# A change to a kernel

A Trainium2 kernel in raw Bass. Each change is traced through the code before it is run; then its result is given, and at the end why.

## The inputs

From the reference program:

~~~python
D_MODEL = 2048
BATCH = 1
SEQ = 128
DEPTH = 2
DEC_BATCH = 1
DEC_SEQ = 128
PAST_LEN = 128
GRID_W = 64
N_MIXERS = 2
NA_HEADS = 16
NA_HEAD_DIM = D_MODEL // NA_HEADS
NA_WIN_ROWS = 8
NA_WIN_COLS = 16
GLA_HEADS = 4
GLA_KEY_DIM = D_MODEL // 2
GLA_VAL_DIM = D_MODEL
GLA_DK = GLA_KEY_DIM // GLA_HEADS
GLA_DV = GLA_VAL_DIM // GLA_HEADS
GLA_GATE_RANK = 16
GLA_GATE_NORM = 16.0
GLA_CHUNK = 64
D_FF = 4 * D_MODEL
ROPE_THETA = 10000.0
EPS = 1e-6
ATTN_Q_BLOCK = 128
N_NA_LAYERS = (DEPTH + 1) // 2
N_GLA_LAYERS = DEPTH // 2
NEG_INF = -1e30
kernel_name = 'hybrid_natten_gla_diffusion_step'
_drawn_inputs = setup_inputs
def setup_inputs(seed: int = 0) -> dict:
    key = jax.random.key(seed)
    ks = jax.random.split(key, 24)
    nrm = lambda k, shape, s: jax.random.normal(k, shape, jnp.float32) * s
    d = D_MODEL
    return {
        'x_prompt': nrm(ks[0], (BATCH, SEQ, d), 1.0),
        'x_sample': nrm(ks[1], (DEC_BATCH, DEC_SEQ, d), 1.0),
        'cache_na_k': nrm(ks[2], (DEC_BATCH, N_NA_LAYERS, NA_HEADS, PAST_LEN, NA_HEAD_DIM), 1.0),
        'cache_na_v': nrm(ks[3], (DEC_BATCH, N_NA_LAYERS, NA_HEADS, PAST_LEN, NA_HEAD_DIM), 1.0),
        'state_gla': nrm(ks[4], (DEC_BATCH, N_GLA_LAYERS, 2, GLA_HEADS, GLA_DK, GLA_DV), 1.0),
        'c': nrm(ks[5], (DEC_BATCH, d), 1.0),
        'c_ctx': nrm(ks[6], (d,), 1.0),
        'w_ada': nrm(ks[7], (DEPTH, d, 6 * d), 0.5 * d ** -0.5),
        'b_ada': nrm(ks[8], (DEPTH, 6 * d), 0.01),
        'norm_g': 1.0 + nrm(ks[9], (DEPTH, 4, d), 0.01),
        'w_qkv_na': nrm(ks[10], (N_NA_LAYERS, d, 3 * d), d ** -0.5),
        'w_o_na': nrm(ks[11], (N_NA_LAYERS, d, d), d ** -0.5),
        'rpb_na': nrm(ks[12], (N_NA_LAYERS, NA_HEADS, 2 * NA_WIN_ROWS - 1, 2 * NA_WIN_COLS - 1), 0.1),
        'w_qkvg_gla': nrm(ks[13], (N_GLA_LAYERS, d, 2 * GLA_KEY_DIM + 2 * GLA_VAL_DIM), d ** -0.5),
        'w_a1_gla': nrm(ks[14], (N_GLA_LAYERS, 2, d, GLA_GATE_RANK), d ** -0.5),
        'w_a2_gla': nrm(ks[15], (N_GLA_LAYERS, 2, GLA_GATE_RANK, GLA_KEY_DIM), GLA_GATE_RANK ** -0.5),
        'b_a_gla': nrm(ks[16], (N_GLA_LAYERS, 2, GLA_KEY_DIM), 0.1),
        'g_head_gla': 1.0 + nrm(ks[17], (N_GLA_LAYERS, GLA_DV), 0.01),
        'w_o_gla': nrm(ks[18], (N_GLA_LAYERS, GLA_VAL_DIM, d), GLA_VAL_DIM ** -0.5),
        'w1_mlp': nrm(ks[19], (DEPTH, d, D_FF), d ** -0.5),
        'w2_mlp': nrm(ks[20], (DEPTH, D_FF, d), D_FF ** -0.5),
    }
def setup_inputs(seed=0):
    import zlib
    import numpy as np
    out = dict(_drawn_inputs(seed))
    spreads = {}
    factors = {'state_gla': 15.741,
     'norm_g': 3.66,
     'rpb_na': 4.019,
     'g_head_gla': 64.0,
     'cache_na_k': 8.0,
     'cache_na_v': 8.0}
    for name, (base, spread) in spreads.items():
        noise = np.random.default_rng([zlib.crc32(name.encode()), seed]).standard_normal(out[name].shape)
        drawn = base * np.exp(spread * noise) if base else spread * noise
        out[name] = __import__('jax').numpy.asarray(drawn.astype(out[name].dtype))
    for name, factor in factors.items():
        out[name] = (out[name] * factor).astype(out[name].dtype)
    return out
~~~

## The kernel

This version passes the check below. Parts that the changes do not touch are left out, as marked.

~~~python
import concourse.bass as bass
from concourse import mybir
from contextlib import ExitStack
import numpy as np
P = 128
D = 2048
KC = D // P
TOK = 128
T2 = 2 * TOK
FF = 4 * D
HID_GROUPS = FF // D
ADA = 6 * D
UNIT_ROWS = 1024
UKC = UNIT_ROWS // P
UC = 256
UNIT = UKC * UC
NA_H = 16
# ... lines 18 to 20 left out
LINE = 2 * GRID_W - 1
N_DR = 3
GLA_H = 4
DK = 256
DV = 512
KEY = GLA_H * DK
# ... lines 27 to 47 left out
    after = [s > t, s < t]
# ... lines 49 to 58 left out
def build_program(nc, x_prompt, x_sample, cache_na_k, cache_na_v, state_gla, c, c_ctx, w_ada, b_ada, norm_g,
# ... lines 60 to 70 left out
    with ctx:
        def sb(name, shape, dt=f32):
            return ctx.enter_context(nc.sbuf_tensor(name, shape, dt))
# ... lines 74 to 80 left out
        SCR = sb("SCR", [P, 3 * KC * T2])
# ... lines 82 to 106 left out
        Y = SCR[:, 2 * S4:3 * S4].rearrange("p (s n) -> p s n", s=2)
        YC = 512
        YN = D // YC
        JUNK = SCR[:, S4:S4 + 2 * YC].rearrange("p (b n) -> p b n", b=2)
# ... lines 111 to 125 left out
        psum = [ctx.enter_context(nc.psum_tensor(f"PS{i}", [P, 512], f32)) for i in range(8)]
        rpb_pad = nc.dram_tensor("rpb_pad", [N_DR, NA_H, LINE], f32, kind="Internal").ap()
        FC = 512
# ... lines 129 to 135 left out
        FIRST_ROWB, FIRST_SELB = psum[7], psum[6]
# ... lines 137 to 169 left out
        block_done = sem("block_done")
        bank_free = sem("bank_free")
# ... lines 172 to 184 left out
        hid_done = sem("hid_done")
        h_ready = sem("h_ready")
        squared, crossed = sem("squared"), sem("crossed")
        SQUARES = [("x", -1, n, b) for n in range(4) for b in range(2)]
        for f in range(4):
            parts = ("y0", "x0", "y1", "x1", "y2", "x2", "g0", "g1", "x3", "g2")
            SQUARES += [(x, f, int(n), b) for x, n in parts for b in range(2) if x == "y" or f < 3]
            SQUARES += [(x, f, 3, b) for b in range(2) for x in "yg" if x == "y" or f < 3]
        SQUARED = {key: number + 1 for number, key in enumerate(SQUARES)}
        sumsq = sem("sumsq")
        std_ready = sem("std_ready")
        x_ready = sem("x_ready")
        xn_ready = sem("xn_ready")
        mod_x = sem("mod_x")
        mod_xs = sem("mod_xs")
        hm_hi = sem("hm_hi")
        MAIN = psum[0:4]
        ROWB = psum[4]
        ROWS_TB = psum[5]
# ... lines 204 to 210 stand in the diff
        GAINY = [x[:, 0:S4].rearrange("p (b n) -> p b n", b=2) for x in (TMP, TMP, SCR, TMP)]
        XJUNK = [x[:, S4 + 4 * YC:S4 + 6 * YC].rearrange("p (b n) -> p b n", b=2) for x in (TMP, TMP, SCR)]
        YG3 = [x[:, S4 + 6 * YC:S4 + 8 * YC].rearrange("p (b n) -> p b n", b=2) for x in (TMP, TMP, SCR, TMP)]
        YJUNK = [x[:, S4:S4 + 2 * YC].rearrange("p (b n) -> p b n", b=2) for x in (TMP, TMP, SCR, TMP)]
        gain_rows = nc.dram_tensor("gain_rows", [4, 2, D], f32, kind="Internal").ap()
        EVAC_INCS = (2, 2, 3, 1)
        gain_ready, gain_turned, gain_row = sem("gain_ready"), sem("gain_turned"), sem("gain_row")
        gain_stored, gain_in, y_gained = sem("gain_stored"), sem("gain_in"), sem("y_gained")
        diag_ready = sem("diag_ready")
        prompt_turned, sample_turned = sem("prompt_turned"), sem("sample_turned")
        prompt_xn, sample_xn = sem("prompt_xn"), sem("sample_xn")
        PLAN_WO0, PLAN_WO, PLAN_V = ((0,), (1,), (), ()), ((0,), (1,), (), ()), ((0, 1), (2, 3), (4, 5), (6, 7))
        PLAN_MLP = ((0,), (1,), (), ())
        def out_units(g, n, a):
            return () if a is None else tuple((g * PU + (a + NB + at), g * GU + (a + SKIP0 + NB + at)) for at in PLAN_MLP[n])
        mod_rows = nc.dram_tensor("mod_rows", [2 * ADA // UC, 2, 2, 4, P], f32, kind="Internal").ap()
        FLUSHES = [(A_QKV0, 32, A_WO0, 0), (32, 40, 40 - SKIP0, FROM0), (40, 64, 64 - SKIP0 - 2 * QU, FROM0 + 2),
                   (64, 80, A_WO1, FROM1), (80, 88, 88 - SKIP, FROM1), (88, A_END, A_MLP1, FROM1 + QUADS1)]
        FLUSH_AT = {(0, 0): 0, (0, 3): 1, (1, 0): 2, (2, 0): 3, (2, 3): 4, (3, 0): 5}
        ROWS = CB[:, 512:1024]
        ROWSUM_T = CB[:, 1024:1024 + P]
        QROW = CB[:, 1152:1152 + UC]
        PICK = [CB[:, 1408 + 32 * b:1440 + 32 * b] for b in range(2)]
        XF = X[:, :, :].rearrange("p b n -> p (b n)")
        QN = QU * UC
        QACC = [XF[:, D + QN * b:D + QN * b + QN] for b in range(2)]
        QTILE = [XF[:, QN * q:QN * q + QN] for q in range(2)]
        x_park = nc.dram_tensor("x_park", [P, 2, D], f32, kind="Internal").ap()
        quad_in = [sem(f"quad_in{q}") for q in range(2)]
        quad_step, quad_summed = sem("quad_step"), sem("quad_summed")
        quad_row, quad_out = sem("quad_row"), sem("quad_out")
        OUT_TILES = (3, 3, 3, 1)
        UP_TILES = KC - sum(OUT_TILES)
        QUAD_SLOT = [k % 2 for k in range(KC)]
        QUAD_BEFORE = [max((p for p in range(k) if QUAD_SLOT[p] == QUAD_SLOT[k]), default=None) for k in range(KC)]
        PER_SLOT = [QUAD_SLOT.count(s) for s in range(2)]
        x_parked, x_back, pick_ready = [sem("x_parked0"), sem("x_parked1")], sem("x_back"), sem("pick_ready")
# ... lines 248 to 253 stand in the diff
            return 4 * f + 2 * b + 1 + pre if f < 3 else 4 * f + b + 1
        def output_base(m):
            return m + 4 * NB * (HID_GROUPS - 1) + 2 * NB
        def evacuated(m0, n, b):
            return m0 * 2 + (4 + 2 * sum(EVAC_INCS[:n]) + EVAC_INCS[n] * (b + 1))
        FIRST_HEADS = 4 * FV
        ORDER = [(x, j) for j in range(NA_H // 2) for x in ("QK" if 2 * j < FIRST_HEADS else "QKV")]
        SLABS = len(ORDER)
        LAST = SLABS - 1
        TAIL = NA_H - 2
        SLAB_OF = {kind: r for r, kind in enumerate(ORDER)}
        HEAD_AT = {h + 2: h for h in range(TAIL)}
        PROBS_AT = {r + 1: h for r, h in HEAD_AT.items()}
        W = 2 * DH
        OQ = SCR[:, 0:S4].rearrange("p (h t) -> p h t", h=NA_H)
        O_HI = HIDF[:, S4:2 * S4].rearrange("p (c t) -> p c t", c=KC)
        O_LO = HIDF[:, 0:S4].rearrange("p (c t) -> p c t", c=KC)
        RING = SCR[:, 2 * S4:3 * S4]
        KR = [RING[:, 512 * j:512 * j + 512].rearrange("p (h t) -> p h t", h=2) for j in range(2)]
# ... lines 273 to 282 left out
        SCORE_B = [psum[5]] * (NA_H - 1) + [psum[4]]
        KEYS_B = [psum[6][:, 0:W]] * (NA_H - 1) + [psum[6][:, W:2 * W]]
        PROBT_B = [psum[6]] * (NA_H - 1) + [psum[7]]
        OUT_B = [psum[7][:, 0:T2]] * (NA_H - 1) + [psum[7][:, T2:2 * T2]]
# ... lines 287 to 300 left out
        def attention_tensor(pe, unit, feature_body, token_body, ada_rows):
            mm, turn = nc.tensor.matmul, nc.tensor.transpose
            def keys(h):
                j, p = h // 2, h % 2
                pe.wait_ge(bank_free, na_evacuated("K", j))
# ... lines 306 to 336 left out
            def outputs(h):
                j, p = h // 2, h % 2
                pe.wait_ge(probt_ready, NA_H if h >= TAIL else h + 1)
                pe.wait_ge(bank_free, na_evacuated("V", j) if h >= FIRST_HEADS else 4 + 2 * M_REST)
# ... lines 341 to 438 left out
        def attention_vector(dve, split_lo, evacuate, halves, quad_tile):
# ... lines 440 to 461 left out
            def evacuate_slab(r):
# ... lines 463 to 465 left out
                elif kind == "K":
# ... lines 467 to 493 left out
        def attention_pool(pool, quad_load):
# ... lines 495 to 502 left out
            pool.wait_ge(bank_free, 4 + 2 * M_REST)
# ... lines 504 to 509 left out
            for h in range(NA_H):
# ... lines 511 to 519 left out
                if h % 2 and h > FIRST_HEADS:
                    pool.wait_ge(bank_free, na_evacuated("V", j))
# ... lines 522 to 550 left out
        LOW_RANK_B = psum[7][0:64, 0:T2]
        Z_B = CUM_B = psum[4]
        QK_B = psum[5]
        AFTER_B = ATT_B = psum[6]
        O_B = psum[7]
        OUT_TB = psum[4:8]
# ... lines 557 to 581 left out
        def gla_tensor(pe, unit, wide_unit, body):
# ... lines 583 to 595 left out
            def turns(n):
# ... lines 597 to 601 left out
                if t == 0:
                    pe.wait_ge(bank_free, slab_evacuated(R_QK + 2 * i + 1))
# ... lines 604 to 641 left out
            def final_state(i, x):
# ... lines 643 to 645 left out
                elif i:
# ... lines 647 to 675 left out
            def between(r):
                n = r - R_ITEM
                i, t = n // 2, n % 2
                def point(p):
# ... lines 680 to 693 left out
                    if p == 1:
                        if t:
                            final_state(i, 2)
                        elif n:
# ... lines 698 to 710 left out
            for i in range(GLA_H):
                first = R_QK + 2 * i
                pe.wait_ge(bank_free, evacuated(M_QKV1 + R_QK, i - 2, 1) if i > 1 else (M_QKV1 + R_QK) * 2 + 2)
                points = [between(first), between(first + 1)]
                for x in range(4):
                    if i == 1 and x == 0:
                        pe.wait_ge(bank_free, (M_QKV1 + R_QK) * 2 + 4)
                    wide_unit(M_QKV1 + R_QK, i, x, FULL(HM), WIDE, lambda x, b: points[x // 2](2 * (x % 2) + b))
            for i in range(len(GATE_INCS)):
                first = R_G + 2 * i
                pe.wait_ge(bank_free, (M_QKV1 + R_G) * 2 + 2 + 2 * i)
# ... lines 722 to 729 left out
        def gla_scalar(act, split_hi):
# ... lines 731 to 756 left out
            def gate_silu(g):
                cols = slice(UC * g, UC * g + UC)
                eg = EG[g % 2]
                act.wait_ge(bank_free, gate_evacuated(g))
# ... lines 761 to 774 left out
            for r in range(R_QK, 3 * D // UC):
# ... lines 776 to 780 left out
                if 0 <= n < ITEMS:
# ... lines 782 to 785 left out
                    elif n:
# ... lines 787 to 808 left out
        def gla_vector(dve, link, split_lo, evacuate):
# ... lines 810 to 848 left out
            def mask(n):
# ... lines 850 to 854 left out
                link(tt(ATTT, ATT_B[:, P:2 * P], ATTSUM[t], ALU.add))
# ... lines 856 to 882 left out
            def evacuate_keys(i):
                m = M_QKV1 + R_QK + 2 * i
                for b in range(2):
                    bank = WIDE[i % 2][b]
                    dve.wait_ge(block_done, m * 2 + b + 7)
                    ts(QKB[i % 2][:, 0, b, :], bank[:, 0:DK], GLA_SCALE, None, ALU.mult)
                    ts(QKB[i % 2][:, 1, b, :], bank[:, DK:2 * DK], 1.0, None, ALU.mult).then_inc(bank_free, EVAC_INCS[i])
            def evacuate_gates(i):
                m = M_QKV1 + R_G + 2 * i
                for b in range(2):
                    dve.wait_ge(block_done, m * 2 + b + 7)
                    ts(GG[:, b, 2 * UC * i:2 * UC * i + 2 * UC], WIDE[i % 2][b][:, :], 1.0, None, ALU.mult).then_inc(
                        bank_free, GATE_INCS[i])
# ... lines 896 to 938 left out
        def gla_pool(pool):
# ... lines 940 to 966 left out
            def rotate(i):
                pool.wait_ge(bank_free, slab_evacuated(R_QK + 2 * i + 1))
                for x in range(2):
# ... lines 970 to 976 left out
                    link(tt(x2, x2, ROT[1], ALU.add))
                pool.sem_inc(sem("rotated"), 1)
# ... lines 979 to 995 left out
        def _(sp):
            def load_slab(m, w, row, col, after=1):
                for u in range(2):
                    sp.wait_ge(lo_done, (m - after) * 2 + u + 3)
                    src = w[ds(row + u * UNIT_ROWS, UNIT_ROWS), ds(col, UC)].rearrange("(c p) n -> p c n", p=P)
                    sp.dma_start(RAW[:, u, :].rearrange("p (c n) -> p c n", c=UKC), src).then_inc(raw_in[u], 16)
            def load_ada(a, layer, col):
                for u in range(2):
                    sp.wait_ge(ada0_used if u == 0 else ada_done, a + 1)
                    src = w_ada[layer, u * UNIT_ROWS:(u + 1) * UNIT_ROWS, ds(col, UC)] \
                        .rearrange("(c p) n -> p c n", p=P)
                    sp.dma_start(ADW[:, u, :].rearrange("p (c n) -> p c n", c=UKC), src).then_inc(ada_in[u], 16)
# ... lines 1008 to 1013 left out
            def load_out(m0, n, w, row, parts=range(4), ada=None, col=0):
                for x in parts:
                    sp.wait_ge(lo_done, m0 * 2 + (4 * n + x + 1))
                    src = w[ds(row + x * YC, YC), col + YC * n:col + YC * n + YC].rearrange("(c p) n -> p c n", p=P)
                    sp.dma_start(RAW[:, x % 2, :].rearrange("p (c n) -> p c n", c=4), src).then_inc(raw_in[x % 2], 16)
# ... lines 1019 to 1021 left out
            def load_first(t, v):
                j, shift = t // 2, t % 2
                col = (1 - shift) * D + FC * j
                if t:
                    sp.wait_ge(first_used, 4 * (t - 1) + v + 1)
                src = w_ada[0, 4 * P * v:4 * P * (v + 1), col:col + FC].rearrange("(c p) n -> p c n", p=P)
                sp.dma_start(FIRST[v], src).then_inc(first_in[v], 16)
            def load_first_weights(q):
# ... lines 1030 to 1032 left out
                src = wq0[FC * j:FC * j + FC, col:col + FC].rearrange("(c p) n -> p c n", p=P)
                sp.dma_start(RAW[:, u, :].rearrange("p (c n) -> p c n", c=FG), src).then_inc(raw_in[u], 16)
            sp.sem_inc(raw_in[0], 16 * M_QKV0)
            sp.sem_inc(raw_in[1], 16 * M_QKV0)
# ... lines 1037 to 1056 left out
            for u, v in enumerate(EARLY):
                sp.wait_ge(first_used, 4 * 7 + v + 1)
                src = wq0[u * UNIT_ROWS:(u + 1) * UNIT_ROWS, ds(na_column(*ORDER[0]), UC)].rearrange("(c p) n -> p c n", p=P)
                sp.dma_start(EARLY_RAW[u].rearrange("p (c n) -> p c n", c=UKC), src).then_inc(first_in[v], 16)
# ... lines 1061 to 1096 left out
            for h in range(GLA_H):
                for x in range(4):
                    sp.wait_ge(lo_done, (M_QKV1 + R_QK) * 2 + (4 * h + x + 1))
                    dst = RAW[:, x % 2, :].rearrange("p (c n) -> p c n", c=4)
                    for j, arrived in enumerate((raw_in, key_in)):
                        src = wq1[x * YC:x * YC + YC, KEY * j + DK * h:KEY * j + DK * h + DK].rearrange(
                            "(c p) n -> p c n", p=P)
                        sp.dma_start(dst[:, :, DK * j:DK * j + DK], src).then_inc(arrived[x % 2], 16)
# ... lines 1105 to 1114 left out
            for q in range(8):
                s, cols = q // 4, slice(YC * (q % 4), YC * (q % 4) + YC)
# ... lines 1117 to 1120 left out
        def _(pe):
            mm = nc.tensor.matmul
            pe.sem_inc(unit0_used, 2 + M_QKV0)
            pe.sem_inc(block_done, 4 + 2 * M_QKV0)
            pe.sem_inc(ada0_used, 1 + A_QKV0)
            pe.sem_inc(ada_done, 1 + A_QKV0)
            pe.sem_inc(quad_summed, 1)
            def unit(m, s, u, passes, quarter=None, between=None):
# ... lines 1129 to 1133 left out
                if quarter:
                    for part in range(2):
                        quarter(2 * u + part)
                        for number, body in enumerate(passes):
                            if part == 0 and number and number == low_from:
                                pe.wait_ge(lo_done, m * 2 + u + 3)
                            for b in range(2):
                                if u == 0 and part == 0 and number == 0:
                                    pe.wait_ge(bank_free, m * 2 + b + 1)
# ... lines 1143 to 1145 left out
                                if number == low_from and part and u:
                                    end.then_inc(block_done, 1)
                                elif number == low_from and part and b:
                                    end.then_inc(unit0_used, 1)
                    return
                for b in range(2):
                    if u == 0:
                        pe.wait_ge(bank_free, m * 2 + b + 1)
# ... lines 1154 to 1160 left out
                    if u == 1:
                        end.then_inc(block_done, 1)
                    elif b == 1:
# ... lines 1164 to 1219 left out
            def modulated(f):
                def wait():
                    pe.wait_ge(mod_x, 4 * f + 4)
                    pe.wait_ge(mod_xs, 4 * f + 4)
                return wait
            def out_half(n, x, b, act, banks=YB):
                hi = WHI[:, x, :].rearrange("p (c n) -> p c n", c=4)
                lo = WLO[:, x, :].rearrange("p (c n) -> p c n", c=4)
                bank = banks[n % 2][b][:, :]
# ... lines 1229 to 1235 left out
            def out_unit(m0, n, x, act, banks=YB, after=None):
                pe.wait_ge(lo_done, m0 * 2 + (4 * n + x + 3))
                for b in range(2):
                    end = out_half(n, x, b, act, banks)
                    if x % 2:
                        end.then_inc(block_done, 1)
                    elif b:
# ... lines 1243 to 1245 left out
            def turn_gain(m0, f):
                pe.wait_ge(gain_ready, f + 1)
                pe.wait_ge(bank_free, m0 * 2 + 4)
                mm(GAIN_TB[0:2 * KC, 0:P], GAIN[:, :, :].rearrange("p k b -> p (k b)"), IDENT, start=True,
                   stop=True).then_inc(gain_turned, 1)
            def out_slab(m0, n, act, waits, between, f=None, banks=YB):
                pe.wait_ge(bank_free, evacuated(m0, n - 2, 1) if n > 1 else m0 * 2 + 2)
# ... lines 1253 to 1255 left out
                for x in range(4):
                    waits(x)
                    out_unit(m0, n, x, act, banks)
                    if f is not None and n == 1 and x == 0:
                        turn_gain(m0, f)
                    between(n, x)
                    if f is not None and n == 0 and x == 2:
                        turn_rows(FLUSH_AT[f, n])
            def last_slab(m0, act, waits, between, f):
                n = YN - 1
                for x in range(4):
                    waits(x)
                    pe.wait_ge(lo_done, m0 * 2 + (4 * n + x + 3))
                    end = out_half(n, x, 0, act)
                    if x == 3:
                        end.then_inc(block_done, 1)
                    between(n, x)
                for x in range(4):
                    end = out_half(n, x, 1, act)
                    if x % 2:
                        end.then_inc(block_done, 1 if x == 1 else 2)
                    else:
                        end.then_inc(unit0_used, 1)
# ... lines 1279 to 1285 stand in the diff
                        ada_rows(first + plan[n][x // 2])
                return between
            def turn_first():
                pe.wait_ge(diag_ready, 1)
                for g in range(4):
                    banks, used = (MAIN[g % 2], MAIN[2 + g % 2]), (prompt_xn, sample_xn)
                    for b, (bank, done, turned) in enumerate(zip(banks, used, (prompt_turned, sample_turned))):
                        if g >= 2:
                            pe.wait_ge(done, g - 1)
                        turn_quarter(bank, b, g).then_inc(turned, 1)
            def turn_quarter(bank, b, g):
                for j in range(4):
                    k = 4 * g + j
                    end = mm(bank[:, P * j:P * j + P], X[:, b, P * k:P * k + P], DIAG[:, b, :], start=True, stop=True)
                return end
            def turn_stream(f, b, quarters):
                banks, used, turned = ((PROMPT_TB, mod_x, prompt_turned), (SAMPLE_TB, mod_xs, sample_turned))[b]
                for g in quarters:
                    if g == 0:
# ... lines 1305 to 1316 stand in the diff
            rows = (P, ADA_BLOCKS, ADA_BLOCKS, 2 * KC)
            off = 0
            for a, n in enumerate(rows):
                end = nc.tensor.transpose(psum[7][:, off:off + n], SMALL[0:n, a, :], IDENT[0:n, 0:n])
                off += n
            end.then_inc(sem("small_turned"), 1)
            pe.wait_ge(sem("ones_set"), 3)
            pe.wait_ge(sem("cond_ready"), 1)
            pe.wait_ge(sem("cond_copied"), 1)
            def first_rows(t, v):
                pe.wait_ge(first_in[v], 16 * (t + 1))
                if v == 0 and t:
                    pe.wait_ge(first_copied, t)
                for j in range(4):
                    end = mm(FIRST_ROWB[32 * j:32 * j + 32, :], CS[:, 4 * v + j, :], FIRST[v][:, j, :],
                             start=(v == 0), stop=(v == 3))
                end.then_inc(first_used, 1)
            def first_select(t):
                pe.wait_ge(first_copied, t + 1)
                if t:
# ... lines 1337 to 1342 left out
            def first_unit(q):
# ... lines 1344 to 1347 left out
                for b in range(2):
                    bank = psum[2 * v + b][:, :]
# ... lines 1350 to 1357 left out
                else:
                    end.then_inc(block_done, 2)
# ... lines 1360 to 1377 left out
            def na_between(n, x):
# ... lines 1379 to 1381 left out
                if n == 0 and x == 1:
                    pe.wait_ge(bank_free, M_WO0 * 2 + 4)
# ... lines 1384 to 1431 left out
        def _(act):
            actv = nc.scalar.activation
            def split_hi(m, s, n=UNIT, units=range(2), keys=0):
                for u in units:
# ... lines 1436 to 1440 left out
                    else:
                        act.wait_ge(block_done, m * 2 + 2)
# ... lines 1443 to 1473 left out
                    actv(HID[:, ds(i * 4 + (2 * s + b), 1), 0:T2].rearrange("p o t -> p (o t)"), RELU[:, b, :],
                         ACT.Copy).then_inc(hid_hi, 1)
            def step(m, s, ada=None, hidden=None, prefetch=True):
                if prefetch:
                    split_hi(m + 1, 1 - s)
                if ada is not None:
                    ada_row(ada[0])
                if hidden is not None:
                    round_hidden(*hidden)
                if ada is not None:
                    store_row(*ada)
            def square(x, f, n, b):
                at = SQUARED[x, f, n, b]
                row = {"x": XX, "y": YY, "g": GG2}[x]
                junk = JUNK if f < 0 else YJUNK[f]
                if at > 2:
                    act.wait_ge(squared, at - 2)
                if x == "x":
                    if f in (0, 1):
# ... lines 1493 to 1499 stand in the diff
                actv(junk[:, at % 2, :], src, ACT.Square, accum_out=ACC[:, row, b, n:n + 1]).then_inc(squared, 1)
            def out_squares(m0, f, n):
                for b in range(2):
                    act.wait_ge(bank_free, evacuated(m0, n, b))
                    square("y", f, n, b)
            def more_squares(f, parts):
                if f is not None and f < 3:
                    for x, n in parts:
# ... lines 1508 to 1514 stand in the diff
            def out_slab(m0, n, ada=(), f=None, last=False, keys=0):
                m = m0 + 2 * n
                if n == 0 and f is not None:
                    fetch_rows(FLUSH_AT[f, 0])
                split_hi(m + 1, 1)
                if n and (f, n) in FLUSH_AT:
                    fetch_rows(FLUSH_AT[f, n])
                if f is not None and n:
                    out_squares(m0, f, n - 1)
                for a, at in ada[:1]:
                    ada_row(a)
                    store_row(a, at)
                if n == 0 and f == 0:
                    quad_store(0, QUAD_UNITS[0], QUAD0_BANK)
                if f is not None and n == YN - 1:
                    more_squares(f, ("x2", "g0", "g1", "x3", "g2"))
                    return
                if not last:
                    split_hi(m + 2, 0, UNIT, range(2), keys)
                for a, at in ada[1:]:
                    ada_row(a)
                    store_row(a, at)
                if 0 < n < YN - 1:
                    more_squares(f, (("x0",), ("x1",))[n - 1])
            def start_squares():
                for n in range(YN):
                    for b in range(2):
                        square("x", -1, n, b)
                norm_std(0, STD, SUMS[:, XX, :])
            def norm_std(r, std, sums):
                act.wait_ge(sumsq, r + 1)
                actv(std, sums, ACT.Sqrt, bias=EPSC[:, :], scale=1.0 / D).then_inc(std_ready, 1)
            def stream_stds(f, b):
                norm_std(norm_number(f, b, 0), STD[:, b:b + 1], SUMS[:, YY, b:b + 1])
                if f < 3:
# ... lines 1550 to 1556 stand in the diff
                               scale=GAIN[:, k, 0:1])
                end.then_inc(mod_x, 1)
            def finish_stage(m0, f, layer=0, j=0):
                actv(GS[:, 22 + f:23 + f], EPSC[:, :], ACT.Sqrt)
                last_squares(m0, f, 0)
                stream_stds(f, 0)
                if f < 3:
                    split_hi(m0 + 2 * YN, 0)
# ... lines 1565 to 1574 stand in the diff
                    modulated_hi(f + 1, 0)
                    modulate(f + 1, shift, 3)
                    for g in range(1, 4):
                        modulated_hi(f + 1, g)
            def modulate_group(f, shift, g):
                act.wait_ge(xn_ready, 4 * f + g + 1)
                for k in range(4 * g, 4 * g + 4):
                    end = actv(SQ[:, k, 0:TOK], SQ[:, k, 0:TOK], ACT.Identity,
                               bias=MODT[:, shift + k, 0:1], scale=GAIN[:, k, 0:1])
                end.then_inc(mod_x, 1)
                modulated_hi(f, g)
            def modulated_hi(f, g):
                act.wait_ge(mod_x, 4 * f + g + 1)
                act.wait_ge(mod_xs, 4 * f + g + 1)
                actv(HM[:, 4 * g:4 * g + 4, 0:T2], SQ[:, 4 * g:4 * g + 4, :], ACT.Copy).then_inc(hm_hi, 1)
            act.wait_ge(sem("ones_set"), 3)
            act.wait_ge(sem("small_turned"), 1)
            actv(NGT[:, :], psum[7][:, 0:P], ACT.Copy).then_inc(sem("gains_ready"), 1)
            actv(BT[:, :], psum[7][:, P:P + 2 * ADA_BLOCKS], ACT.Copy).then_inc(sem("biases_ready"), 1)
            actv(CC, psum[7][:, P + 2 * ADA_BLOCKS:P + 2 * ADA_BLOCKS + 2 * KC], ACT.Copy).then_inc(
# ... lines 1595 to 1603 left out
            act.sem_inc(row_ready, A_QKV0)
            act.sem_inc(quad_row, 1)
            act.sem_inc(quad_out, 16)
            act.sem_inc(hi_done, 2 * M_QKV0)
# ... lines 1608 to 1625 left out
            for u, v in enumerate(EARLY):
# ... lines 1627 to 1629 left out
                else:
                    act.wait_ge(block_done, M_REST * 2 + 2)
                actv(WHI[:, 2 * (M_REST % 2) + u, :], EARLY_RAW[u], ACT.Copy).then_inc(hi_done, 1)
                act.sem_inc(raw_in[u], 16)
# ... lines 1634 to 1666 left out
        def _(dve):
# ... lines 1668 to 1675 left out
            dve.sem_inc(lo_done, 2 + 2 * M_QKV0)
            dve.sem_inc(bank_free, 2 * M_REST)
            dve.sem_inc(hid_done, 2)
            dve.sem_inc(quad_step, 1)
# ... lines 1680 to 1688 left out
                                     AX.X).then_inc(rows_summed, 1)
            def add_biases(i):
                first, end = 2 * FLUSHES[i][0], 2 * FLUSHES[i][1]
                dve.wait_ge(rows_turned, i + 1)
                tt(MODT[:, first:end, :], ROWS_TB[:, 0:2 * (end - first)].rearrange("p (k b) -> p k b", b=2),
                   BT[:, first:end].unsqueeze(2).broadcast_to([P, end - first, 2]), ALU.add).then_inc(mod_done, 1)
                dve.wait_ge(mod_done, i + 1)
            def evacuate(m, s, how):
                for b in range(2):
                    dve.wait_ge(block_done, m * 2 + b + 5)
                    how(MAIN[2 * s + b], b).then_inc(bank_free, 1)
            def halves(dst, bank):
                return nc.vector.reduce_sum(dst, bank.rearrange("p (h t) -> p t h", h=2), AX.X)
            def to_blocks(dst, first):
                return lambda i, s: lambda bank, b: halves(
                    dst[:, ds(i * 4 + (first + 2 * s + b), 1), :].rearrange("p o t -> p (o t)"), bank)
            def to_tokens(dst, col):
                return lambda i, s: lambda bank, b: ts(
                    dst[:, b, ds(i * (2 * UC) + (col + s * UC), UC)], bank[:, 0:UC], 1.0, None, ALU.mult)
            def store_gain(f):
# ... lines 1709 to 1719 stand in the diff
                if f in (0, 1):
                    dve.wait_ge(x_back, 32 + 16 * f)
                if n:
                    dve.wait_ge(crossed, at - 2)
                nc.vector.scalar_tensor_tensor(XJUNK[f][:, b, :], gained(f, b, n), 1.0, X[:, b, YC * n:YC * n + YC], ALU.mult,
                                               ALU.mult, accum_out=ACC[:, XG, b, n:n + 1]).then_inc(crossed, 1)
            def quad_tile(q, k, slot, at):
                dve.wait_ge(quad_in[slot], q * (32 * PER_SLOT[slot]) + (at * 32 + 32))
                if isinstance(k, int) and k == 0:
                    dve.wait_ge(quad_summed, q + 1)
                    for b in range(2):
                        end = ts(QACC[b], QTILE[slot], CS[:, 0, b:b + 1], None, ALU.mult)
                else:
                    dve.wait_ge(quad_step, q * KC + (k + 1))
                    for b in range(2):
                        scale = CS[:, ds(k, 1), b:b + 1].rearrange("p o n -> p (o n)")
                        end = nc.vector.scalar_tensor_tensor(QACC[b], QTILE[slot], scale, QACC[b], ALU.mult, ALU.add)
                end.then_inc(quad_step, 1)
            def quad_out_tile(q, n, x):
# ... lines 1739 to 1741 left out
            def out_slab(m0, n, add, f=None, last=False, dst=Y, banks=YB, quad=None):
# ... lines 1743 to 1767 left out
                for b in range(2):
                    evacuate_out(m, n, b, add, dst, banks, b + 7)
            def evacuate_out(m, n, b, add, dst, banks, ends):
                bank, y = banks[n % 2][b][:, :], dst[:, b, YC * n:YC * n + YC]
                dve.wait_ge(block_done, m * 2 + ends)
                if add:
                    end = tt(y, bank, y, ALU.add)
                else:
                    end = ts(y, bank, 1.0, None, ALU.mult)
                end.then_inc(bank_free, EVAC_INCS[n])
            def rstd(r, dst, std=STD):
                dve.wait_ge(std_ready, r + 1)
                link(nc.vector.reciprocal(dst, std))
            def diag(b):
                ts(DIAG[:, b, :], IDENT, XR[:, b:b + 1], None, ALU.mult).then_inc(diag_ready, 1)
            def gain(layer, norm, mod, plus):
                first = ADA_BLOCKS * layer + KC * mod
                ng = NGT[:, (4 * layer + norm) * KC:(4 * layer + norm + 1) * KC]
                link(ts(GAIN[:, :, :], MODT[:, first:first + KC, :], plus, None, ALU.add))
                link(tt(GAIN[:, :, :], GAIN[:, :, :],
                        ng.unsqueeze(2).broadcast_to([P, KC, 2]), ALU.mult))
            def gain_post(f, layer, norm, mod):
                gain(layer, norm, mod, 0.0)
                dve.sem_inc(gain_ready, 1)
            def residual(f, n, b):
                dve.wait_ge(y_gained, 8 * f + 2 * n + b + 1)
                if f == 3:
                    dve.wait_ge(x_back, 64)
                x = X[:, b, YC * n:YC * n + YC]
                nc.vector.scalar_tensor_tensor(x, gained(f, b, n), YR[:, b:b + 1], x, ALU.mult, ALU.add).then_inc(
# ... lines 1798 to 1805 stand in the diff
                    dve.wait_ge(squared, SQUARED["y", f, n, b])
                    nc.vector.reduce_sum(SUMS[:, YY, s], ACC[:, YY, b], AX.X).then_inc(sumsq, 1)
                    rstd(norm_number(f, b, 0), YR[:, s], STD[:, s])
                    return
                cross(f, n, b)
                dve.wait_ge(squared, SQUARED["g", f, n, b])
                dve.wait_ge(crossed, 8 * f + 7 + b)
                nc.vector.reduce_sum(SUMS[:, :, b], ACC[:, :, b], AX.X).then_inc(sumsq, 1)
                dve.wait_ge(sumsq, norm_number(f, b, 0) + 1)
                link(ts(TWICE[:, s], SUMS[:, XG, s], 2.0, None, ALU.mult))
                rstd(norm_number(f, b, 0), YR[:, s], STD[:, s])
                stt = nc.vector.scalar_tensor_tensor
                link(stt(SUM1[:, s], SUMS[:, GG2, s], YR[:, s], TWICE[:, s], ALU.mult, ALU.add))
                link(stt(SUM2[:, s], SUM1[:, s], YR[:, s], SUMS[:, XX, s], ALU.mult, ALU.add))
                ts(XSUM[:, s], SUM2[:, s], 0.0, None, ALU.max).then_inc(sumsq, 1)
                residual(f, 0, b)
                rstd(norm_number(f, b, 1), XR[:, s], STD[:, s])
                diag(b)
            def both_norms(f, m0, add, layer, norm, mod):
                flush = FLUSH_AT.get((f, YN - 1))
                stream_norm(m0, f, 0, add)
                if flush is not None:
                    add_biases(flush)
                gain(layer, norm, mod, 1.0)
                dve.sem_inc(sem("pre_gain"), 1)
                residual(f, 1, 0)
                split_lo(m0 + 2 * YN, 0, UNIT, (0,))
                residual(f, 2, 0)
                residual(f, 3, 0)
                split_lo(m0 + 2 * YN, 0, UNIT, (1,))
                stream_norm(m0, f, 1, add)
# ... lines 1837 to 1843 stand in the diff
                    for k in range(4 * g, 4 * g + 4):
                        at = P * (k % 4)
# ... lines 1846 to 1856 stand in the diff
                             ALU.mult, ALU.add)
                end.then_inc(mod_xs, 1)
            def modulated_lo(f, g):
                q = slice(4 * g, 4 * g + 4)
                dve.wait_ge(hm_hi, 4 * f + g + 1)
                tt(HM[:, q, T2:2 * T2], SQ[:, q, :], HM[:, q, 0:T2].bitcast(f32), ALU.subtract).then_inc(h_ready, 1)
            dve.wait_ge(sem("cond_exp"), 1)
            link(nc.vector.memset(CS[:, :, :], 0.0))
            link(ts(CE, CE, 1.0, None, ALU.add))
            link(nc.vector.reciprocal(CE, CE))
            tt(CS[:, :, 0:2], CC.rearrange("p (s c) -> p c s", s=2), CE.rearrange("p (s c) -> p c s", s=2),
               ALU.mult).then_inc(sem("cond_ready"), 1)
            dve.wait_ge(squared, 8)
            nc.vector.reduce_sum(SUMS[:, XX, :], ACC[:, XX], AX.X).then_inc(sumsq, 1)
            rstd(0, XR)
            for b in range(2):
                end = ts(DIAG[:, b, :], IDENT, XR[:, b:b + 1], None, ALU.mult)
            end.then_inc(diag_ready, 1)
            for g in range(4):
                dve.wait_ge(sample_turned, g + 1)
# ... lines 1877 to 1881 left out
            def first_modt(t):
                j, shift = t // 2, t % 2
                first = (1 - shift) * KC + FG * j
                at = 2 * FG * (t % 2)
                dve.wait_ge(first_sel, t + 1)
                tt(MODT[:, first:first + FG, :], FIRST_SELB[:, at:at + 2 * FG].rearrange("p (b s) -> p b s", b=FG),
                   BT[:, first:first + FG].unsqueeze(2).broadcast_to([P, FG, 2]), ALU.add).then_inc(first_mod, 1)
# ... lines 1889 to 1892 left out
            for j in range(4):
                first_modt(2 * j)
                q = slice(FG * j, FG * j + FG)
                link(ts(GAIN[:, q, :], MODT[:, KC + FG * j:KC + FG * j + FG, :], 1.0, None, ALU.add))
# ... lines 1897 to 1900 left out
                dve.sem_inc(xn_ready, 1)
                modulate_sample(j, 0)
                modulated_lo(0, j)
                for q in {0: (2, 3), 1: (6,), 2: (), 3: (10, 11)}[j]:
                    first_lo(q)
            def first_values(v):
                for b in range(2):
                    ts(FIRST_V[:, v, b, :], psum[2 * v + b][:, :], 1.0, None, ALU.mult).then_inc(
                        bank_free if v < 2 else first_out, 1)
# ... lines 1910 to 1915 left out
            dve.wait_ge(block_done, 4 + 2 * M_QKV0 + first_last + 1)
# ... lines 1917 to 1920 left out
            dve.wait_ge(block_done, 4 + 2 * M_REST)
# ... lines 1922 to 1940 left out
            def mlp_group(g, layer, m, complete=False, quad=None, add=True):
# ... lines 1942 to 1949 left out
                for n in range(YN):
                    out_slab(g * (4 * NB) + (m + 2 * NB), n, add, 2 * layer + 1 if complete else None,
                             complete and layer and n == YN - 1, quad=quad)
            def hidden_body(g, i, layer, m, quad=None, tiles=()):
                for s in range(2):
# ... lines 1955 to 1960 left out
                    for b in range(2):
                        dve.wait_ge(hid_done, k + b + 1)
                        dve.wait_ge(block_done, slab * 2 + b + 5)
                        halves(RELU[:, b, :], MAIN[2 * s + b]).then_inc(bank_free, 1)
                    for b in range(2):
                        dve.wait_ge(bank_free, slab * 2 + b + 5)
# ... lines 1967 to 1984 left out
            for n in range(YN):
                residual(3, n, 0)
            stream_norm(output_base(M_MLP1), 3, 1, True)
            for n in range(YN):
                residual(3, n, 1)
        @block.gpsimd
        def _(pool):
# ... lines 1992 to 2006 left out
            for qr in range(2):
                for kr in range(2):
                    src = bass.AP(rpb_pad.tensor, (qr + kr) * NA_H * LINE,
                                  [[1, GRID_W], [LINE, NA_H], [1, GRID_W]])
                    pool.dma_start(BIAS[GRID_W * qr:GRID_W * qr + GRID_W, :, GRID_W * kr:GRID_W * kr + GRID_W],
                                   src).then_inc(sem("bias_in"), 16)
            pool.wait_ge(sem("bias_in"), 64)
            pool.wait_ge(sem("window_in"), 16)
            nc.gpsimd.tensor_tensor(BIAS, BIAS, WINM[:, :].unsqueeze(1).broadcast_to([P, NA_H, P]), ALU.add).then_inc(
# ... lines 2016 to 2025 left out
            def quad_load(q, k):
# ... lines 2027 to 2029 left out
                elif q:
# ... lines 2031 to 2102 left out
~~~

## The check

Each version is built for the chip and then run in the instruction-level simulator with its race detector on. The run must end, and the outputs must be finite and agree with the reference within bounds. A version can fail by a data race, a semaphore race, a deadlock, NaN or inf, wrong values, a read of memory that it has not written, or a refusal by the build. The simulator fills memory that was never written with NaN and refuses most reads of bytes that still belong to an earlier tile. The race detector takes semaphore waits and drains, with what follows from them, as order. Queue order serves between TensorE's matmuls and transposes, except in the row-tile case below; on another engine it does not order a compute instruction's write after an earlier compute instruction's read, whatever the distance. It also counts as data races, when nothing orders them, two engines on one PSUM bank and 32-partition quadrant, reads included; two matmuls from different row tiles of one tiling mode into one bank and quadrant; and two Pool instructions in which different Q7 cores both read or both write the same 16 partitions, the cores being counted from each operand's start partition. A wait on an engine's compute instruction covers its earlier compute instructions. Most reads of SBUF or PSUM bytes last written under another tensor's name are refused, padding included.

## Change 1, to the kernel above

~~~diff
--- before.py
+++ after.py
@@ -204,7 +204,7 @@
         YB = [psum[0:2], psum[6:8]]
         WIDE = [psum[0:2], psum[2:4]]
         GAIN_TB = psum[2]
-        PROMPT_TB, SAMPLE_TB = [psum[4], psum[6]], [psum[5], psum[7], psum[2], psum[3]]
+        PROMPT_TB, SAMPLE_TB = [psum[4], psum[6], psum[3]], [psum[5], psum[7], psum[2], psum[3]]
         BETWEEN_ROWB = psum[1]
         QUAD0_BANK = psum[3]
         GAIN_ROW = WINM[0:2 * KC, :]
@@ -248,6 +248,8 @@
         NORM_OF = ((0, 0, 1, 2), (1, 0, 3, 5), (2, 1, 1, 2), (3, 1, 3, 5))
         def rows_stored(a):
             return a * 32 - A_QKV0 * 32
+        def kept(f, n):
+            return f in (0, 2) and n == YN - 1
         def gained(f, b, n):
             return YG3[f][:, b, :] if n == YN - 1 else Y[:, b, YC * n:YC * n + YC]
         def norm_number(f, b, pre):
@@ -1279,7 +1281,7 @@
                     if x == 0 and (f, n) in FLUSH_AT:
                         turn_rows(FLUSH_AT[f, n])
                     if x == 2 and f < 3:
-                        turn_stream(f + 1, 0, range(2))
+                        turn_stream(f + 1, 0, range(1))
             def planned_ada(first, plan):
                 def between(n, x):
                     if first is not None and x % 2 == 0 and x // 2 < len(plan[n]):
@@ -1305,12 +1307,15 @@
                         pe.wait_ge(diag_ready, 2 * f + b)
                     pe.wait_ge(x_ready, 8 * (f - 1) + 4 * b + g + 1)
                     if g >= len(banks):
-                        pe.wait_ge(used, 4 * f + g - 1)
+                        pe.wait_ge(used, 4 * f + (g - len(banks) + 1))
+                    if b and g == 3:
+                        pe.wait_ge(mod_x, 4 * f + 3)
                     turn_quarter(banks[g % len(banks)], b, g).then_inc(turned, 1)
             def turn_rest(f, m0):
-                turn_stream(f, 0, range(2, 4))
+                turn_stream(f, 0, range(1, 3))
                 pe.wait_ge(bank_free, evacuated(m0, YN - 2, 1))
                 ada_rows(BETWEEN[f - 1], BETWEEN_ROWB)
+                turn_stream(f, 0, range(3, 4))
                 turn_stream(f, 1, range(4))
                 pe.wait_ge(row_ready, BETWEEN[f - 1] + 1)
             pe.wait_ge(sem("small_in"), 6 * 16)
@@ -1493,7 +1498,7 @@
                         act.wait_ge(x_back, 32 + 16 * f)
                     src = X[:, b, YC * n:YC * n + YC]
                 elif x == "y":
-                    src = Y[:, b, YC * n:YC * n + YC]
+                    src = YB[n % 2][b][:, :] if kept(f, n) else Y[:, b, YC * n:YC * n + YC]
                 else:
                     src = gained(f, b, n)
                     act.wait_ge(y_gained, 8 * f + 2 * n + b + 1)
@@ -1508,7 +1513,10 @@
                         for b in range(2):
                             square(x, f, int(n), b)
             def last_squares(m0, f, b):
-                act.wait_ge(bank_free, evacuated(m0, YN - 1, b))
+                if kept(f, YN - 1):
+                    act.wait_ge(y_gained, 8 * f + 2 * (YN - 1) + b + 1)
+                else:
+                    act.wait_ge(bank_free, evacuated(m0, YN - 1, b))
                 square("y", f, YN - 1, b)
                 if f < 3:
                     square("g", f, YN - 1, b)
@@ -1550,7 +1558,7 @@
                     norm_std(norm_number(f, b, 1), STD[:, b:b + 1], XSUM[:, b:b + 1])
             def modulate(f, shift, g):
                 act.wait_ge(prompt_turned, 4 * f + g + 1)
-                bank = PROMPT_TB[g % 2]
+                bank = PROMPT_TB[g % 3]
                 for k in range(4 * g, 4 * g + 4):
                     at = P * (k % 4)
                     end = actv(SQ[:, k, 0:TOK], bank[:, at:at + P], ACT.Identity, bias=MODT[:, shift + k, 0:1],
@@ -1565,10 +1573,10 @@
                     shift = ADA_BLOCKS * layer + KC * j
                     act.wait_ge(sem("pre_gain"), f + 1)
                     modulate(f + 1, shift, 0)
-                    modulate(f + 1, shift, 1)
                 last_squares(m0, f, 1)
                 stream_stds(f, 1)
                 if f < 3:
+                    modulate(f + 1, shift, 1)
                     ada_row(BETWEEN[f], False, BETWEEN_ROWB)
                     modulate(f + 1, shift, 2)
                     store_row(BETWEEN[f], BETWEEN[f] + (SKIP if f else SKIP0))
@@ -1709,11 +1717,13 @@
                 dve.wait_ge(gain_turned, f + 1)
                 ts(GAIN_ROW, GAIN_TB[0:2 * KC, 0:P], 1.0, None, ALU.mult).then_inc(gain_row, 1)
             def gain_y(f, n, b):
-                y = Y[:, b, YC * n:YC * n + YC]
+                y = YB[n % 2][b][:, :] if kept(f, n) else Y[:, b, YC * n:YC * n + YC]
                 dve.wait_ge(gain_in, 32 * (f + 1))
                 if n < YN - 1:
                     dve.wait_ge(squared, SQUARED["y", f, n, b])
                 tt(gained(f, b, n), y, GAINY[f][:, b, YC * n:YC * n + YC], ALU.mult).then_inc(y_gained, 1)
+                if kept(f, n):
+                    dve.sem_inc(bank_free, EVAC_INCS[n])
             def cross(f, n, b):
                 at = 8 * f + 2 * n + b + 1
                 dve.wait_ge(y_gained, at)
@@ -1798,8 +1808,11 @@
                     x_ready, 1)
             def stream_norm(m0, f, b, add):
                 n = YN - 1
-                evacuate_out(m0 + 2 * n, n, b, add, Y, YB, (5, 8)[b])
-                dve.wait_ge(bank_free, evacuated(m0, n, b))
+                if kept(f, n):
+                    dve.wait_ge(block_done, (m0 + 2 * n) * 2 + (5, 8)[b])
+                else:
+                    evacuate_out(m0 + 2 * n, n, b, add, Y, YB, (5, 8)[b])
+                    dve.wait_ge(bank_free, evacuated(m0, n, b))
                 gain_y(f, n, b)
                 s = slice(b, b + 1)
                 if f == 3:
@@ -1837,7 +1850,7 @@
                 residual(f, 1, 1)
                 shift = ADA_BLOCKS * layer + KC * (mod - 1)
                 for g in range(4):
-                    if g + 2 < YN:
+                    if g + 2 < YN and not (f == 1 and g == 1):
                         residual(f, g + 2, 1)
                     dve.wait_ge(sample_turned, 4 * (f + 1) + g + 1)
                     bank = SAMPLE_TB[g]
@@ -1846,11 +1859,13 @@
                         end = ts(SQ[:, k, TOK:T2], bank[:, at:at + P], GAIN[:, k, 1:2], MODT[:, shift + k, 1:2],
                                  ALU.mult, ALU.add)
                     end.then_inc(mod_xs, 1)
-                    if g == 1:
-                        modulated_lo(f + 1, 0)
-                        modulated_lo(f + 1, 1)
-                modulated_lo(f + 1, 2)
-                modulated_lo(f + 1, 3)
+                    if f == 1 and g == 0:
+                        residual(f, 3, 1)
+                    if f == 1:
+                        modulated_lo(f + 1, g)
+                    elif g % 2:
+                        modulated_lo(f + 1, 0 if g == 1 else 2)
+                        modulated_lo(f + 1, g)
             def modulate_sample(g, shift):
                 for k in range(4 * g, 4 * g + 4):
                     end = ts(SQ[:, k, TOK:T2], SQ[:, k, TOK:T2], GAIN[:, k, 1:2], MODT[:, shift + k, 1:2],
~~~

### Trace

1. Hunks in order.
 - `PROMPT_TB` gains `psum[3]`.
 - `kept(f, n)` is new: true for f 0 and 2 at n = 3.
 - `last_slab` turns prompt quarter 0 only, where it turned 0 and 1.
 - `turn_stream`: the reuse wait becomes `g - len(banks) + 1`, and sample quarter 3 gains a `mod_x` wait. `turn_rest` turns prompt 1 and 2, then ada rows into `psum[1]`, then prompt 3, then the sample.
 - `square("y")` reads `YB[n % 2][b]` when kept. `last_squares` then waits on `y_gained`.
 - `modulate` picks `g % 3`, and `modulate(..., 1)` moves behind `stream_stds(f, 1)`.
 - `gain_y` reads PSUM when kept and adds `dve.sem_inc(bank_free, 1)`. `stream_norm` then skips the evacuation.
 - `both_norms`: for f = 1 the residual of n = 3 and the `modulated_lo` calls move. The other f keep the pairs.

2. Bank rotation. Prompt quarters 0 to 3 go to banks 4, 6, 3, 4. `modulate` uses `PROMPT_TB[g % 3]`, the same banks. Quarter 3 waits `mod_x >= 4f + 1`. `modulate` for quarter 0 ends with the (4f+1)th increment, so bank 4 has been read. Quarters 0 to 2 need no reuse wait among themselves. The sample has four banks, so its reuse wait never applies.

3. Bank 3 is shared by prompt quarter 2 and sample quarter 3. Can PE overwrite it under ScalarE's read? `if b and g == 3: pe.wait_ge(mod_x, 4 * f + 3)` waits for the increment of quarter 2, the third of the stage. VectorE's sample read follows `sample_turned`, which follows that wait, so the two readers of bank 3 are ordered as well.

4. Older users of bank 3 before prompt quarter 2: `QUAD0_BANK` is read by `quad_store` in ScalarE's `out_slab` at n = 0, f = 0; `MAIN[3]` and `WIDE[1][1]` are read by VectorE evacuations. Quarter 2 waits for `x_ready` of `residual(f, 2, 0)`, a VectorE instruction behind `squared >= SQUARED["g", f, 3, 0]`, a late ScalarE instruction. A wait on an engine's compute instruction covers its earlier compute instructions, so both kinds of read are ordered.

5. Kept product, b = 0: bank 6. `last_slab` puts `block_done` on the x = 3 matmul. `stream_norm` waits `(m0 + 6) * 2 + 5`, the value the evacuation used. `gain_y` reads bank 6 on VectorE, and ScalarE's square of the same bank waits `y_gained >= 8f + 7`. That is the increment on the multiply for b = 0 (8f + 6 + 0 + 1), so the two reads cannot collide. For b = 1, bank 7 and 8f + 8 match.

6. Next writers of banks 6 and 7. Prompt quarter 1 writes bank 6 after `x_ready` of `residual(f, 1, 0)`. That residual stands behind the wait for the "g" square of n = 3, b = 0, whose number in `SQUARES` is directly after the "y" square. Both reads of bank 6 are therefore complete. Sample quarter 1 writes bank 7 after `residual(f, 1, 1)`, with the same chain for b = 1. Both are ordered without `bank_free`.

7. Does the unattached `dve.sem_inc(bank_free, 1)` release something early? It can fire before the multiply completes. The PSUM page of the Trainium skill warns that a sequencer increment is no completion signal. Values after n = 2 are 2·m0 + 18; the two increments give 19 and 20. Slab m0 + 8 waits 17 and 18. Slab m0 + 9 waits 19 and 20, for banks 2 and 3, not 6 and 7. Those banks were last read by `modulate` and the sample loop, and after f = 0 `modulated(1)` asks for `mod_x` and `mod_xs` of 8. The early increment exposes none of the kept banks.

8. Could these increments meet a wait meant for another instruction? `turn_rest` waits 2·m0 + 18. Slab 2 adds 3 twice from 12. If an evacuation were outstanding, at most 15 + 2 = 17 is reached, below 18. The deeper ordering, of slab 2's evacuations before the increment, comes through `gain_y(f, 2, b)`, which waits for `squared` and so for ScalarE's `bank_free` wait. The place of that call is in left-out lines. The wait 19 belongs to the next stage, far behind. The total per stage is unchanged: 1 per b.

9. Legality. `tt(gained, y, GAINY)` has one PSUM input and an SBUF output. The activation reads one bank of 512 fp32 and writes SBUF. Both are allowed. Nothing printed reads `Y` for n = 3 at f 0 or 2: `gained` takes `YG3`. For f 0 and 2 the `add` argument is not shown in the calls; an accumulating projection would lose a term, but `evacuated` there describes one slab group of a w_o product, which needs no earlier partial sum.

10. Deadlock, stage end. ScalarE: modulate 0, squares b = 1, stds, modulate 1, ada row, modulate 2, store, modulated_hi 0, modulate 3. PE: last slab with prompt 0, then prompt 1, 2, ada rows, prompt 3, sample. Prompt 1 and 2 need only the b = 0 residuals, issued before `stream_norm(…, 1)`. Modulate 0 needs `pre_gain` and prompt 0. Squares b = 1 need VectorE's multiply, which needs `block_done` 8 from the last slab, before `turn_rest`. Prompt 3 needs modulate 0; sample 3 needs modulate 2, which needs the ada rows PE has already issued. No cycle appears.

11. VectorE loop at f = 1. g = 0: `residual(1, 2, 1)`, sample 0, `residual(1, 3, 1)`, `modulated_lo(2, 0)`. The last waits `hm_hi >= 9`; ScalarE's `modulated_hi(2, 0)` needs `mod_x` 9 and `mod_xs` 9, both given. It stands behind modulate 2, not behind anything of sample 1. g = 1 skips the residual; the order remains 2, 3, so `x_ready` counts still name the right quarter. g = 2, 3 have g + 2 ≥ 4. For f = 0 or 2, g = 1 gives lo 0, 1 and g = 3 gives 2, 3, needing hm_hi 4, which follows mod_xs 4. All close.

12. Bank 4 after the stage: quarter 3 is now read there by modulate 3, one later than before. A later row product into `ROWB` follows the first unit of the next stage. For full-stage waits `mod_x >= 4f + 4` closes it. Where quarters are used, `modulated_hi` 1 comes after modulate 3 on ScalarE, so a wait for the second quarter covers it too. The body lines are left out. Bank 1 stays guarded by the final `row_ready` wait.

13. Weighing: counts, banks and cycles all agree in the printed lines. The riskiest new access is the double read of kept banks 6 and 7, closed by `act.wait_ge(y_gained, 8 * f + 2 * (YN - 1) + b + 1)` and the `x_ready` chain. The remaining doubt is the unattached `bank_free` increment, a possible semaphore race in left-out context. The forecast is a pass.

Verdict before the run: it passes the check (chance of passing: 77 in 100).

### Result

The version passed the check.

## Why change 1 passed

A near version failed with a data race:

~~~text
PsumBankConflict: PSUM bank conflict (core 0): Activation READ(PS6) and the earlier DVE READ(PS6) both use PSUM bank 6, partitions 0-31, and nothing orders them: the earlier instruction is DVE instruction #327 and engine Activation is only synchronized with DVE instructions through #320.
Prior Instruction I-13687 : DVE TensorTensor wait:S[gain_in]>=32 out=[dt.float32@TMP_set+7168:[[8192, 128], [1, 512]]] in=[dt.float32@PS6_set:[[512, 128], [1, 512]], dt.float32@TMP_set+1536:[[8192, 128], [1, 512]]] op=AluOpType.mult  update:S[y_gained]++1
[cut]
~~~

From that version to this one:

~~~diff
--- before.py
+++ after.py
@@ -1515,5 +1515,5 @@
             def last_squares(m0, f, b):
                 if kept(f, YN - 1):
-                    act.wait_ge(block_done, (m0 + 2 * YN - 2) * 2 + (5, 8)[b])
+                    act.wait_ge(y_gained, 8 * f + 2 * (YN - 1) + b + 1)
                 else:
                     act.wait_ge(bank_free, evacuated(m0, YN - 1, b))
~~~

At f 0 and 2, `kept` leaves the last projection slab in PSUM banks 6 and 7, and two engines read each bank: VectorE in `gain_y` and ScalarE in `square("y", ...)`. The rule comes from the message and the PSUM skill page alike: two engines on one bank and quadrant need an order, reads included.

The line that supplies it is `act.wait_ge(y_gained, 8 * f + 2 * (YN - 1) + b + 1)`. `gain_y` attaches that increment to its multiply, so the wait covers the end of VectorE's read: 7 for f = 0, b = 0 and 8 for b = 1.

The near version waited for `block_done` at `(m0 + 2 * YN - 2) * 2 + (5, 8)[b]`. That orders ScalarE after the matmul only, and VectorE's multiply waits for the same value. The message shows a DVE TensorTensor mult on PS6 with `gain_in>=32`, which is f = 0, and its update is `y_gained`. Activation was synchronized with DVE only through #320, not #327. The Activation side is likely the square of b = 0, since the message does not print that instruction.

Later writers are held too: the residuals that raise `x_ready` follow the wait for the "g" square, which is directly after the "y" square in `SQUARES`.

On a chip. No chip run of this version is shown, and a pass in the simulator leaves that open.

The trace in hindsight. Step 5 decided it: it named the two readers of bank 6 and the `y_gained` values 8f + 7 and 8f + 8, which recount correctly. Step 6 closed the overwriting of both banks.

Step 11 has two false numbers. It says "needing hm_hi 4, which follows mod_xs 4", but `modulated_lo(f + 1, 3)` waits for `hm_hi` at 4(f + 1) + 4, and `modulated_hi(f + 1, 3)` waits for `mod_xs` at the same value, which is 8 for f = 0 and 16 for f = 2. No cycle follows from the right values.

Steps 4, 8, 9 and 12 rest partly on left-out lines: older uses of bank 3, the place of `gain_y(f, 2, b)`, the `add` argument and the row products into `ROWB`. The pass settles the doubt about the unattached `bank_free` increment for the simulator's checks only.

To carry over. When a change lets two engines read a result straight from one PSUM bank and quadrant, check that the second reader's wait covers the first reader's completion, and not merely the matmul that produced the data.
